# A change to a kernel

A Trainium2 kernel in Tile. Each change is traced through the code before it is run; then its result is given, and at the end why.

## The reference

~~~python
import numpy as np
def setup_inputs():
    batch, seq_len, vocab = 8, 1024, 8192
    logits = np.random.randn(batch, seq_len, vocab).astype(np.float32)
    labels = np.random.randint(0, vocab, (batch, seq_len)).astype(np.int32)
    return {
        "logits": logits,
        "labels": labels,
    }
def reference(logits: np.ndarray, labels: np.ndarray) -> np.ndarray:
    logits_max = np.max(logits, axis=-1, keepdims=True)
    exp_logits = np.exp(logits - logits_max)
    softmax = exp_logits / np.sum(exp_logits, axis=-1, keepdims=True)
    batch, seq_len, vocab = logits.shape
    one_hot = np.zeros_like(logits)
    batch_idx = np.arange(batch)[:, None]
    seq_idx = np.arange(seq_len)[None, :]
    one_hot[batch_idx, seq_idx, labels] = 1.0
    return (softmax - one_hot).astype(np.float32)
import numpy as _np_drawn
_drawn = setup_inputs
def setup_inputs():
    _np_drawn.random.seed(115843249)
    return _drawn()
~~~

## The kernel

This version passes the check below.

~~~python
from contextlib import ExitStack
import concourse.bass as bass
import concourse.tile as tile
from concourse import mybir
from concourse._compat import with_exitstack
P = 128
G = 2
SLOTS = 3
LOADS = "sssrrwwwwwwwwwwwwwwwwwwwwwwwwrrr"
STORES = "rrwrwrwrwrwrwrwrwrwrwrwrwrrrrrrr"
ORDER = "rrbbbbbbbbbbbbbbbbbbbbbbbrrrrrrr"
@with_exitstack
def kernel_body(
    ctx: ExitStack,
    tc: tile.TileContext,
    logits: bass.AP,
    labels: bass.AP,
    out: bass.AP,
):
    nc = tc.nc
    fp32 = mybir.dt.float32
    i32 = mybir.dt.int32
    i16 = mybir.dt.int16
    u8 = mybir.dt.uint8
    bf16 = mybir.dt.bfloat16
    Act = mybir.ActivationFunctionType
    Alu = mybir.AluOpType
    x_nv = logits.flatten_outer_dims()
    o_nv = out.flatten_outer_dims()
    N, V = x_nv.shape
    T = N // P
    B = T // G
    W = V // 4
    lab_bp = labels.rearrange("a b -> (a b)").rearrange("(b q) -> b q", q=G * P)
    x_b = x_nv.rearrange("(b p j) v -> b p j v", p=P, j=G)
    o_b = o_nv.rearrange("(b p j) v -> b p j v", p=P, j=G)
    const = ctx.enter_context(tc.tile_pool(name="const", bufs=1))
    psum = ctx.enter_context(tc.tile_pool(name="psum", bufs=1, space=bass.MemoryType.PSUM))
    X = const.tile([P, SLOTS, G, V], fp32)
    lab_raw = const.tile([B, G * P], labels.dtype)
    lab_f = const.tile([B, G, P], fp32)
    ident = const.tile([B, B], fp32)
    lab = const.tile([P, G, B], i32)
    part = const.tile([P, G, B], i32)
    word = const.tile([P, G, B], fp32)
    unit = const.tile([P, G, B], fp32)
    minus = const.tile([P, G, B], fp32)
    count16 = const.tile([P, W], i16)
    away = const.tile([P, W], bf16)
    m, s, r = (const.tile([P, T], fp32, name=n) for n in ("m", "s", "r"))
    hot = psum.tile([P, G, W], i32)
    lab_ps = hot[:, 0, :].bitcast(fp32)[:, :T].rearrange("p (j b) -> p j b", j=G)
    with tc.tile_critical():
        sem = tc.alloc_semaphore
        got = [[sem(f"got{i}{q}") for q in range(4)] for i in range(SLOTS)]
        put = [[sem(f"put{i}{q}") for q in range(4)] for i in range(SLOTS)]
        lab_got, dve, act, pe, pool = (sem(n) for n in ("lab_got", "dve", "act", "pe", "pool"))
        count = {}
        def run(engine, waits, counter, method, **operands):
            waits = list(dict.fromkeys(waits))
            for w in waits[:-1]:
                engine.wait_ge(*w)
            instruction = getattr(engine, method)(**operands)
            for w in waits[-1:]:
                instruction._wait_ge(*w)
            step = 16 if method == "dma_start" else 1
            instruction.then_inc(counter, step)
            count[counter.name] = count.get(counter.name, 0) + step
            return counter, count[counter.name]
        every, rows = slice(0, P), slice(0, G)
        one = [slice(j, j + 1) for j in range(G)]
        halves = [slice(i, P, 2) for i in range(2)]
        quarters = [slice(i, P, 4) for i in range(4)]
        PIECES = {
            "r": [(every, js) for js in one],
            "s": [(ps, js) for js in one for ps in halves],
            "w": [(every, rows)],
            "h": [(ps, rows) for ps in halves],
            "q": [(ps, rows) for ps in quarters],
        }
        def meets(a, b):
            sets = [[set(range(*d.indices(n))) for d, n in zip(p, (P, G))] for p in (a, b)]
            return all(x & y for x, y in zip(*sets))
        loaded, stored = {}, {}
        maxed, summed, marked, finished, freed = {}, {}, {}, {}, {}
        def load(b):
            loaded[b] = []
            before = stored.get(b - SLOTS, [])
            for q, piece in enumerate(PIECES[LOADS[b]]):
                ps, js = piece
                free = [w for other, w in before if meets(piece, other)]
                queue = nc.scalar if LOADS[b] == "s" and ps == halves[1] else nc.sync
                w = run(
                    queue, free, got[b % SLOTS][q], "dma_start",
                    out=X[ps, b % SLOTS, js, :], in_=x_b[b, ps, js, :],
                )
                loaded[b].append((piece, w))
        def store(t):
            b, j = divmod(t, G)
            stored.setdefault(b, [])
            for q, piece in enumerate(PIECES[STORES[b]]):
                ps, js = piece
                if js.stop != j + 1:
                    continue
                w = run(
                    nc.scalar, [finished[t]], put[b % SLOTS][q], "dma_start",
                    out=o_b[b, ps, js, :], in_=X[ps, b % SLOTS, js, :],
                )
                stored[b].append((piece, w))
        def row(t):
            return X[:, t // G % SLOTS, t % G, :]
        def at(tile_, t):
            return tile_[:, t % G, t // G : t // G + 1]
        def row_max(t):
            b, j = divmod(t, G)
            arrived = {w[0].name: w for piece, w in loaded[b] if meets(piece, (every, one[j]))}
            maxed[t] = run(
                nc.vector, arrived.values(), dve, "tensor_reduce",
                out=m[:, t : t + 1], in_=row(t), axis=mybir.AxisListType.X, op=Alu.max, negate=True,
            )
        def exponentials(t):
            w = run(
                nc.scalar, [maxed[t]], act, "activation",
                out=row(t), in_=row(t), func=Act.Exp, bias=m[:, t : t + 1], scale=1.0,
                accum_out=s[:, t : t + 1],
            )
            summed[t] = w
        def mark(t):
            if t >= T:
                return
            w = run(
                nc.scalar, ([made] if t < G else [freed[t - G]]) + ([marked[t - 1]] if t else []), act, "activation",
                out=away[:], in_=count16[:], func=Act.Abs, bias=at(word, t), scale=1.0,
            )
            marked[t] = run(
                nc.scalar, [w], act, "activation",
                out=hot[:, t % G, :], in_=away[:], func=Act.Relu, bias=at(unit, t), scale=at(minus, t),
            )
        def finish(t, n=1):
            w = run(nc.vector, [summed[t]], dve, "reciprocal", out=r[:, t : t + 1], in_=s[:, t : t + 1])
            bytes_ = hot[:, t % G, :].bitcast(u8)
            for i in range(n):
                c = slice(i * V // n, (i + 1) * V // n)
                last = run(
                    nc.vector, [marked[t], w] if i == 0 else [], dve, "scalar_tensor_tensor",
                    out=row(t)[:, c], in0=row(t)[:, c], scalar=r[:, t : t + 1], in1=bytes_[:, c],
                    op0=Alu.mult, op1=Alu.subtract,
                )
            finished[t] = freed[t] = last
        w_raw = run(nc.scalar, [], lab_got, "dma_start", out=lab_raw[:], in_=lab_bp)
        for b in range(SLOTS):
            load(b)
        w = run(nc.gpsimd, [], pool, "memset", ap=ident[:], constant=0.0)
        w_ident = run(
            nc.gpsimd, [w], pool, "affine_select",
            out=ident[:], in_=ident[:], compare_op=Alu.not_equal, fill=1.0,
            base=0, pattern=[[-1, B]], channel_multiplier=1,
        )
        w_made = run(
            nc.gpsimd, [], pool, "iota", out=count16[:], pattern=[[1, W]], base=0, channel_multiplier=0
        )
        step = mybir.dt.size(labels.dtype) // 4
        lab32 = lab_raw[:].bitcast(i32).rearrange("b (p j s) -> b j p s", j=G, s=step)
        w_lab = run(nc.vector, [w_raw], dve, "tensor_copy", out=lab_f[:], in_=lab32[:, :, :, 0])
        for j in range(G):
            w = run(
                nc.tensor, [w_ident, w_lab], pe, "transpose",
                out=lab_ps[:, j, :], in_=lab_f[:, j, :], identity=ident[:],
            )
        w = run(nc.vector, [w], dve, "tensor_copy", out=lab[:], in_=lab_ps)
        w = run(
            nc.vector, [w], dve, "tensor_scalar",
            out=part[:], in0=lab[:], scalar1=2, scalar2=None, op0=Alu.arith_shift_right,
        )
        w_word = run(
            nc.vector, [w], dve, "tensor_scalar",
            out=word[:], in0=part[:], scalar1=-1.0, scalar2=None, op0=Alu.mult,
        )
        w = run(
            nc.vector, [w_word], dve, "tensor_scalar",
            out=lab[:], in0=lab[:], scalar1=3, scalar2=None, op0=Alu.bitwise_and,
        )
        w = run(
            nc.vector, [w], dve, "tensor_copy", out=minus[:], in_=lab[:]
        )
        powers = [256.0**k for k in range(4)]
        w = run(
            nc.vector, [w], dve, "tensor_scalar",
            out=unit[:], in0=minus[:], scalar1=0.0, scalar2=powers[0], op0=Alu.is_equal, op1=Alu.mult,
        )
        for k in (1, 2, 3):
            w = run(
                nc.vector, [w], dve, "tensor_scalar",
                out=part[:].bitcast(fp32), in0=minus[:], scalar1=float(k),
                scalar2=powers[k], op0=Alu.is_equal, op1=Alu.mult,
            )
            w = run(
                nc.vector, [w], dve, "tensor_tensor",
                out=unit[:], in0=unit[:], in1=part[:].bitcast(fp32), op=Alu.add,
            )
        made_dve = run(
            nc.vector, [w], dve, "tensor_scalar",
            out=minus[:], in0=unit[:], scalar1=-1.0, scalar2=None, op0=Alu.mult,
        )
        nc.scalar.wait_ge(*w_made)
        made = made_dve
        row_max(0)
        exponentials(0)
        mark(0)
        mark(1)
        for b in range(B):
            t0, t1 = b * G, b * G + 1
            nxt = t1 + 1
            if ORDER[b] == "b":
                if t0 not in maxed:
                    row_max(t0)
                    exponentials(t0)
                row_max(t1)
                exponentials(t1)
                finish(t0)
                store(t0)
                mark(t0 + G)
                finish(t1)
                store(t1)
                mark(t1 + G)
                if b + SLOTS < B:
                    load(b + SLOTS)
                continue
            if t0 not in maxed:
                row_max(t0)
                exponentials(t0)
            row_max(t1)
            finish(t0)
            exponentials(t1)
            store(t0)
            mark(t0 + G)
            ahead = nxt < T and ORDER[b + 1] == "r"
            if ahead:
                row_max(nxt)
            finish(t1, 1 if t1 + 1 < T else 2)
            if ahead:
                exponentials(nxt)
            store(t1)
            mark(t1 + G)
            if b + SLOTS < B:
                load(b + SLOTS)
        for b in range(B - SLOTS, B):
            for _, w in stored[b]:
                nc.scalar.wait_ge(*w)
_INS = ['logits', 'labels']
_OUTS = [((8, 1024, 8192), 'float32')]
def kernel(**inputs):
    import numpy as _np
    import concourse.bacc as _bacc
    import concourse.tile as _tile
    from concourse import mybir as _mybir
    from concourse.bass_utils import run_bass_kernel_spmd as _run
    nc = _bacc.Bacc("TRN2", target_bir_lowering=False, num_devices=1)
    arrays, args = {}, []
    for name in _INS:
        a = _np.ascontiguousarray(inputs[name])
        if a.dtype.kind in "iu":
            a = a.astype(_np.int64)
        arrays[f"in_{name}_dram"] = a
        args.append(nc.dram_tensor(f"in_{name}_dram", a.shape, _mybir.dt.from_np(a.dtype), kind="ExternalInput").ap())
    for i, (shape, dtype) in enumerate(_OUTS):
        dt = _mybir.dt.from_np(_np.dtype(dtype))
        args.append(nc.dram_tensor(f"out_{i}_dram", shape, dt, kind="ExternalOutput").ap())
    with _tile.TileContext(nc) as tc:
        kernel_body(tc, *args)
    r = _run(nc, [arrays], core_ids=[0])
    got = tuple(r.results[0][f"out_{i}_dram"] for i in range(len(_OUTS)))
    return got[0]
~~~

## The check

Each version is built for the chip and then run in the instruction-level simulator with its race detector on. The run must end, and the outputs must be finite and agree with the reference within bounds. A version can fail by a data race, a semaphore race, a deadlock, NaN or inf, wrong values, a read of memory that it has not written, or a refusal by the build. The simulator fills memory that was never written with NaN and refuses most reads of bytes that still belong to an earlier tile. Tile gives a tile its slot at its first write; tiles of one tag take their slots in the order in which the code first writes them, while other ready work may be reordered; a deadlock over slots is found when the kernel is built.

## Change 1, to the kernel above

~~~diff
--- before.py
+++ after.py
@@ -30,7 +30,9 @@
     N, V = x_nv.shape
     T = N // P
     B = T // G
-    W = V // 4
+    C = 1664
+    D = V - C
+    W = D // 4
     lab_bp = labels.rearrange("a b -> (a b)").rearrange("(b q) -> b q", q=G * P)
     x_b = x_nv.rearrange("(b p j) v -> b p j v", p=P, j=G)
     o_b = o_nv.rearrange("(b p j) v -> b p j v", p=P, j=G)
@@ -45,7 +47,9 @@
     word = const.tile([P, G, B], fp32)
     unit = const.tile([P, G, B], fp32)
     minus = const.tile([P, G, B], fp32)
-    count16 = const.tile([P, W], i16)
+    count16 = const.tile([P, max(C, W)], i16)
+    flag = const.tile([P, C], bf16)
+    tail = const.tile([P, G, B], fp32)
     away = const.tile([P, W], bf16)
     m, s, r = (const.tile([P, T], fp32, name=n) for n in ("m", "s", "r"))
     hot = psum.tile([P, G, W], i32)
@@ -82,7 +86,7 @@
             sets = [[set(range(*d.indices(n))) for d, n in zip(p, (P, G))] for p in (a, b)]
             return all(x & y for x, y in zip(*sets))
         loaded, stored = {}, {}
-        maxed, summed, marked, finished, freed = {}, {}, {}, {}, {}
+        maxed, summed, inverse, marked, finished, flagged, trimmed, freed = ({} for _ in range(8))
         def load(b):
             loaded[b] = []
             before = stored.get(b - SLOTS, [])
@@ -103,7 +107,7 @@
                 if js.stop != j + 1:
                     continue
                 w = run(
-                    nc.scalar, [finished[t]], put[b % SLOTS][q], "dma_start",
+                    nc.scalar, [finished[t], trimmed[t]], put[b % SLOTS][q], "dma_start",
                     out=o_b[b, ps, js, :], in_=X[ps, b % SLOTS, js, :],
                 )
                 stored[b].append((piece, w))
@@ -130,7 +134,7 @@
                 return
             w = run(
                 nc.scalar, ([made] if t < G else [freed[t - G]]) + ([marked[t - 1]] if t else []), act, "activation",
-                out=away[:], in_=count16[:], func=Act.Abs, bias=at(word, t), scale=1.0,
+                out=away[:], in_=count16[:, :W], func=Act.Abs, bias=at(word, t), scale=1.0,
             )
             marked[t] = run(
                 nc.scalar, [w], act, "activation",
@@ -138,15 +142,33 @@
             )
         def finish(t, n=1):
             w = run(nc.vector, [summed[t]], dve, "reciprocal", out=r[:, t : t + 1], in_=s[:, t : t + 1])
+            inverse[t] = w
             bytes_ = hot[:, t % G, :].bitcast(u8)
             for i in range(n):
-                c = slice(i * V // n, (i + 1) * V // n)
+                c = slice(i * D // n, (i + 1) * D // n)
                 last = run(
                     nc.vector, [marked[t], w] if i == 0 else [], dve, "scalar_tensor_tensor",
                     out=row(t)[:, c], in0=row(t)[:, c], scalar=r[:, t : t + 1], in1=bytes_[:, c],
                     op0=Alu.mult, op1=Alu.subtract,
                 )
             finished[t] = freed[t] = last
+        def scale_tail(t):
+            w = run(
+                nc.scalar, [inverse[t]], act, "activation",
+                out=row(t)[:, D:], in_=row(t)[:, D:], func=Act.Copy, bias=0.0, scale=r[:, t : t + 1],
+            )
+            trimmed[t] = run(
+                nc.gpsimd, [w, flagged[t]], pool, "tensor_tensor",
+                out=row(t)[:, D:], in0=row(t)[:, D:], in1=flag[:], op=Alu.subtract,
+            )
+            flag_tail(t + 1)
+        def flag_tail(t):
+            if t >= T:
+                return
+            flagged[t] = run(
+                nc.gpsimd, [trimmed[t - 1]] if t else [w_made, made], pool, "tensor_scalar",
+                out=flag[:], in0=count16[:, :C], scalar1=at(tail, t), scalar2=None, op0=Alu.is_equal,
+            )
         w_raw = run(nc.scalar, [], lab_got, "dma_start", out=lab_raw[:], in_=lab_bp)
         for b in range(SLOTS):
             load(b)
@@ -157,7 +179,7 @@
             base=0, pattern=[[-1, B]], channel_multiplier=1,
         )
         w_made = run(
-            nc.gpsimd, [], pool, "iota", out=count16[:], pattern=[[1, W]], base=0, channel_multiplier=0
+            nc.gpsimd, [], pool, "iota", out=count16[:], pattern=[[1, max(C, W)]], base=0, channel_multiplier=0
         )
         step = mybir.dt.size(labels.dtype) // 4
         lab32 = lab_raw[:].bitcast(i32).rearrange("b (p j s) -> b j p s", j=G, s=step)
@@ -172,6 +194,10 @@
             nc.vector, [w], dve, "tensor_scalar",
             out=part[:], in0=lab[:], scalar1=2, scalar2=None, op0=Alu.arith_shift_right,
         )
+        w = run(
+            nc.vector, [w], dve, "tensor_scalar",
+            out=tail[:], in0=lab[:], scalar1=-float(D), scalar2=None, op0=Alu.add,
+        )
         w_word = run(
             nc.vector, [w], dve, "tensor_scalar",
             out=word[:], in0=part[:], scalar1=-1.0, scalar2=None, op0=Alu.mult,
@@ -206,6 +232,7 @@
         made = made_dve
         row_max(0)
         exponentials(0)
+        flag_tail(0)
         mark(0)
         mark(1)
         for b in range(B):
@@ -218,9 +245,11 @@
                 row_max(t1)
                 exponentials(t1)
                 finish(t0)
+                scale_tail(t0)
                 store(t0)
+                finish(t1)
+                scale_tail(t1)
                 mark(t0 + G)
-                finish(t1)
                 store(t1)
                 mark(t1 + G)
                 if b + SLOTS < B:
@@ -232,6 +261,7 @@
             row_max(t1)
             finish(t0)
             exponentials(t1)
+            scale_tail(t0)
             store(t0)
             mark(t0 + G)
             ahead = nxt < T and ORDER[b + 1] == "r"
@@ -240,6 +270,7 @@
             finish(t1, 1 if t1 + 1 < T else 2)
             if ahead:
                 exponentials(nxt)
+            scale_tail(t1)
             store(t1)
             mark(t1 + G)
             if b + SLOTS < B:
~~~

### Trace

1. The diff, hunk by hunk.
- Constants: V=8192, T=64, B=32, C=1664, D=6528, W=1632 (was 2048). `hot` becomes [128,2,1632] i32 in PSUM.
- New SBUF tiles `flag` [128,1664] bf16 and `tail` [128,2,32] fp32; `count16` becomes [128,1664], `away` [128,1632].
- New dicts `inverse`, `flagged`, `trimmed`.
- `store` also waits on `trimmed[t]` (semaphore `pool`).
- `mark` reads `count16[:, :W]`.
- `finish` covers columns 0..6527 only. `scale_tail` adds a ScalarE Copy and a GpSimd subtract on columns 6528..8191; `flag_tail` adds a GpSimd `is_equal` into `flag`.
- `iota` writes 1664 values.
- `tail = lab - D` enters the VectorE chain.
- `flag_tail(0)` in the prologue; `scale_tail` calls in both loop branches; in the "b" branch `mark(t0 + G)` moves after `finish(t1)` and `scale_tail(t1)`.

2. PSUM geometry. A bank is 2048 bytes per partition. Before, one row of `hot` was 2048×4 = 8192 bytes, so j=0 held banks 0-3 and j=1 banks 4-7. Now a row is 1632×4 = 6528 bytes. Counting from a bank-aligned start, `hot[:, 0, :]` is bytes 0..6527 and `hot[:, 1, :]` is bytes 6528..13055. Bank 3 spans 6144..8191, so it holds the last 384 bytes of j=0 and the first 1664 bytes of j=1, on all four quadrants. The Trainium skill, "PSUM — Partial Sum Buffer", states that two engines on one bank and quadrant at once collide even at disjoint columns, and that guarding must go by bank, not address. All code sits in `tc.tile_critical()`, so only the hand-written waits order these accesses.

3. Is bank 3 shared in the prologue? ScalarE issues `exponentials(0)`, `mark(0)`, `mark(1)`. The Relu of `mark(1)` has `out=hot[:, t % G, :]` with j=1, touching banks 3-6. Its waits: the Abs waits `[made]` and `marked[0]`, the Relu waits on the Abs. VectorE, b=0, ORDER "r": `row_max(1)`, then `finish(0)`, whose `scalar_tensor_tensor` reads `bytes_ = hot[:, 0, :]` (banks 0-3) after `[marked[t], w]`, that is `marked[0]` and the reciprocal. With `act` counts: exp(0)=1, mark(0)=2,3, mark(1)=4,5. `finish(0)` waits act≥1 and act≥3, never act≥5. The Relu of `mark(1)` waits on nothing from `finish(0)`, and `row_max(1)` waits only on `got` semaphores of `loaded[0]`. The ScalarE write of bank 3 and the VectorE read of bank 3 are unordered. This pair exists in the first trip on every schedule.

4. Does it recur? In the "r" branch with b=0: `mark(2)` writes j=0 after `freed[0]` and `marked[1]`; `finish(1)` reads j=1 after `marked[1]` and `summed[1]`. `mark(2)` is issued on ScalarE after `exponentials(1)`, so it runs in the same window as `finish(1)`, with no wait between them: bank 3 again. In the "b" branch with b=10 (t0=20, t1=21): `mark(22)` follows the Copy of `scale_tail(21)`, which waits `inverse[21]`, the reciprocal, not `finished[21]`. The read of j=1 in `finish(21)` is then still free to overlap the Relu of `mark(22)` on j=0. `mark(23)` (j=1) is followed on ScalarE by `exponentials(22)`; `finish(22)` waits on that and on `marked[22]`, with no explicit wait on `marked[23]`; this pair is not needed for the finding. At b=31, `mark(64)` and `mark(65)` return at `if t >= T`, so the last trip adds no Relu write.

5. `lab_ps` is the first 64 fp32 of j=0, in bank 0. `mark(0)` waits `made`, the end of the VectorE chain that read it. Unchanged by W.

6. Values in the head. `word = -(label >> 2)`, and `count16[:, :W]` spans 0..1631. A label of 6527 gives word 1631, byte 3, which is byte 6527 of `bytes_`, whose length is 1632×4 = D. A label of 6528 gives word 1632, outside the range, so every distance is at least 1 and the Relu gives 0. For t=63, n=2, the slices are 0..3263 and 3264..6527. Head columns agree with the reference.

7. Values in the tail. `tail` is computed from `lab` before `bitwise_and` overwrites it; `w_word` waits on the `tail` instruction and the `bitwise_and` waits on `w_word`. Label 8191 gives 1663, the last column of `count16[:, :C]`; labels below 6528 give a negative number that matches nothing. `flag` holds 0 or 1, exact in bf16. The Copy multiplies by `r`, the subtract removes the flag, which is softmax minus one-hot.

8. Writers before first reads. `flag_tail(0)` waits `[w_made, made]`: the `iota` (pool=3) and the chain end, later than `tail`. `flag` is first written there (pool=4) and first read by the subtract of t=0, which waits `flagged[0]` (pool=5 on completion). `flag_tail(1)` waits `trimmed[0]` before rewriting `flag`. Every GpSimd pair on `flag` has a semaphore between them. `scale_tail` is called in order 0,1,…,63, so `flagged[t]` exists at each call.

9. The X tail. The Copy waits `inverse[t]`, which waited `summed[t]`, the Exp that wrote the row and `s`. The Copy and subtract touch columns 6528 up, `finish` columns below 6528: disjoint SBUF bytes. For a "w" store only t1 issues, waiting `finished[t1]` and `trimmed[t1]`; `trimmed[t1]` follows `flagged[t1]`, which waited `trimmed[t0]`, so row t0's tail is covered. Reloads wait on the `put` entries as before.

10. Deadlock? "b" branch, b=2: ScalarE runs exp(4), exp(5), Copy(4), store(4), Copy(5), mark(6), store(5), mark(7). `finish(4)` and `finish(5)` need `marked[4]`, `marked[5]`, issued in trip b=1. Copy(5) needs the reciprocal of `finish(5)`, behind `finish(4)`, which needs nothing later on ScalarE. GpSimd waits only on Copies and its own count. No cycle forms. `pool`, `act` and `dve` each keep a single incrementing engine, so counts stay unambiguous.

11. Legality and space. Both new GpSimd instructions use SBUF operands only (`X`, `flag`, `count16`, `tail`). PSUM use falls to 13056 of 16384 bytes before padding to whole banks. SBUF: `count16` 4096→3328, `away` 4096→3264, `flag` +3328, `tail` +256, net +1984 bytes. Total: X 196608, `lab_raw` 2048, `lab_f` 1024, `ident` 128, six label tiles 1536, 3328+3328+3264, `m,s,r` 768 = 212032, under the roughly 212800 usable, by about 800 bytes before padding. On a Copy with a pointer `scale` and on GpSimd with mixed dtypes the Trainium skill does not say that either is refused.

12. Weighing. The space fits narrowly, values and SBUF ordering close, and no cycle appears. A build refusal over space or the Copy operands remains possible but is not shown by the printed lines. The bank-3 overlap between the Relu of `mark(1)` and the `scalar_tensor_tensor` of `finish(0)` has no ordering wait, arises at t=0, and repeats in later trips. The forecast is a data race in the form of a PSUM bank conflict.

Verdict before the run: it fails with a data race (chance of passing: 12 in 100).

### Result

The version failed with a data race.

~~~text
PsumBankConflict: PSUM bank conflict (core 0): Activation WRITE(hot_77) and the earlier DVE READ(hot_77) both use PSUM bank 3, partitions 0-31, and nothing orders them: the earlier instruction is DVE instruction #19 and engine Activation is only synchronized with DVE instructions through #16.
Prior Instruction I-132 : DVE TensorScalarPtr wait:S[dve]>=18 out=[dt.float32@X_61_set:[[49152, 128], [1, 6528]]] in=[dt.float32@X_61_set:[[49152, 128], [1, 6528]], dt.float32@r_76_set:[[64, 128], [1, 1]], dt.uint8@hot_77_set:[[13056, 128], [1, 6528]]] op0=AluOpType.mult reverse0=False op1=AluOpType.subtract reverse1=False apply_transpose=False is_tensor_scalar_addr=False is_scalar_tensor_tensor=True is_tensor_tensor_scan=False negate_second_output=False  update:S[dve]++1
Current Instruction I-127 : ACT Activation wait:S[act]>=4 out=[dt.int32@hot_77_set+1632:[[3264, 128], [1, 1632]]] in=[dt.bfloat16@away_73_set:[[1632, 128], [1, 1632]], dt.float32@unit_68_set+32:[[64, 128], [1, 1]], dt.float32@minus_69_set+32:[[64, 128], [1, 1]], 0] func=ActivationFunctionType.Relu  update:S[act]++1
~~~

## Trying a fix

Step 3 found it, on step 2's geometry: I-127 is the Relu of `mark(1)`, waiting `act` >= 4; I-132 is DVE #19 in `finish(0)`, while Activation knows DVE through #16, `row_max(0)`. A repair must give each row of `hot` whole banks; this covers every trip.

~~~diff
--- before.py
+++ after.py
@@ -53,5 +53,5 @@
     away = const.tile([P, W], bf16)
     m, s, r = (const.tile([P, T], fp32, name=n) for n in ("m", "s", "r"))
-    hot = psum.tile([P, G, W], i32)
+    hot = psum.tile([P, G, V // 4], i32)
     lab_ps = hot[:, 0, :].bitcast(fp32)[:, :T].rearrange("p (j b) -> p j b", j=G)
     with tc.tile_critical():
@@ -139,5 +139,5 @@
             marked[t] = run(
                 nc.scalar, [w], act, "activation",
-                out=hot[:, t % G, :], in_=away[:], func=Act.Relu, bias=at(unit, t), scale=at(minus, t),
+                out=hot[:, t % G, :W], in_=away[:], func=Act.Relu, bias=at(unit, t), scale=at(minus, t),
             )
         def finish(t, n=1):
~~~

Each row of `hot` again takes 8192 bytes, so j=0 holds banks 0-3 and j=1 banks 4-7; `freed` and `marked` order the uses within a row. PSUM is exactly full at 16384 bytes, as before the change. `finish` reads only the D bytes that the Relu writes, so the unused end is never read. The remaining risk is a hidden fault in the new ScalarE Copy or the GpSimd instructions, whose waits appear complete. Chance of passing: 91 in 100.

The patched version passed the check.

The run confirms that no conflict or other fault shows with rows of whole banks, and that the build accepts the patch; the patched version was not run on a chip. The patch cures the fault: it adds no wait, and keeps the new split of the columns between VectorE, ScalarE and GpSimd. It gives up only the PSUM saved by the narrower tile, one bank of 2048 bytes per partition. The "must" in the try is too strong: with the narrow tile, waits that order every Relu write of bank 3 against the VectorE reads of the other row would also remove the fault.

## Why change 1 failed

The rule comes from the Trainium skill, "PSUM — Partial Sum Buffer": two engines must not use one bank and quadrant at once, even at disjoint columns. Before the change the same waits sufficed, because the 8192-byte rows shared no bank.

A chip would likely be harmed: that page reports the collision error and mostly wrong data for the reader when such accesses overlap, though a write that collided only with a read landed intact (not run on a chip).

The trace in hindsight. Steps 2 and 3 decide the case and hold; step 2 assumed a bank-aligned start, which the bank number in the message bears out. Step 10 is false in one detail: it lists `store(4)` among what ScalarE runs at b=2, but `STORES[2]` is "w", so `store(4)` issues no DMA and only `store(5)` does. Its finding of no cycle is unaffected. The doubts of steps 11 and 12 are settled for the build: it accepted the tiles in SBUF, the Copy with a pointer `scale` and the mixed-dtype GpSimd operands. The later overlaps of step 4 were not reported by a run; they rest on the shared bank, which the patched version does not have.

To carry over. When a change alters the row width of a PSUM tile whose rows are used by different engines under hand-written waits, recompute each row's byte range against the 2048-byte banks. Where rows now share a bank on the same quadrant, either give them a pitch of whole banks, or see that every two uses of that bank by different engines are ordered, by waits already there or by added ones.
